# A change to a kernel

A Trainium2 kernel in raw Bass. Each change is traced through the code before it is run; then its result is given, and at the end why.

## The inputs

From the reference program:

~~~python
D_MODEL = 1024
BATCH = 1
SEQ = 512
DEPTH = 1
DEC_BATCH = 8
DEC_SEQ = 4
PAST_LEN = 4096
PAGE_SIZE = 128
CHUNK = 128
D_A = D_MODEL
H_A = 4
DH_A = D_A // H_A
D_RNN = D_MODEL
H_B = 8
BLK_B = D_RNN // H_B
CONV_W = 4
LRU_C = 8.0
N_GROUPS = 4
E_PER_GROUP = 8
N_EXPERTS = N_GROUPS * E_PER_GROUP
D_EXPERT = 256
TOP_K_INNER = 2
EPS = 1e-6
D_IN = 2 * D_A + D_RNN + 2 * D_MODEL
SPLITS = (D_A, 2 * D_A, 2 * D_A + D_RNN, 2 * D_A + D_RNN + D_MODEL)
kernel_name = 'hybrid_gmlp_rglru_hmoe_step'
_drawn_inputs = setup_inputs
def setup_inputs(seed: int = 0) -> dict:
    key = jax.random.key(seed)
    ks = jax.random.split(key, 32)
    f32 = jnp.float32
    nrm = lambda k, shape, scale: jax.random.normal(k, shape, f32) * scale
    a_c = jax.random.uniform(ks[10], (DEPTH, D_RNN), f32, 0.9, 0.999)
    a0 = a_c ** (1.0 / LRU_C)
    return {
        'x_prompt': nrm(ks[0], (BATCH, SEQ, D_MODEL), 1.0),
        'x_sample': nrm(ks[1], (DEC_BATCH, DEC_SEQ, D_MODEL), 1.0),
        'state_lru_h': nrm(ks[2], (DEPTH, DEC_BATCH, D_RNN), 0.5),
        'state_conv': nrm(ks[3], (DEPTH, DEC_BATCH, CONV_W - 1, D_RNN), 1.0),
        'norm1': 1.0 + nrm(ks[4], (DEPTH, D_MODEL), 0.05),
        'w_in': nrm(ks[5], (DEPTH, D_MODEL, D_IN), D_MODEL ** -0.5),
        'ln_g': 1.0 + nrm(ks[6], (DEPTH, D_A), 0.05),
        'ln_b': nrm(ks[7], (DEPTH, D_A), 0.05),
        'w_s': nrm(ks[8], (DEPTH, H_A, CHUNK, CHUNK), CHUNK ** -0.5),
        'b_s': 1.0 + nrm(ks[9], (DEPTH, H_A, CHUNK), 0.1),
        'conv_w': nrm(ks[11], (DEPTH, CONV_W, D_RNN), CONV_W ** -0.5),
        'conv_b': nrm(ks[12], (DEPTH, D_RNN), 0.02),
        'lru_lambda': jnp.log(a0) - jnp.log1p(-a0),
        'w_rg_a': nrm(ks[13], (DEPTH, H_B, BLK_B, BLK_B), BLK_B ** -0.5),
        'b_rg_a': nrm(ks[14], (DEPTH, H_B, BLK_B), 0.02),
        'w_rg_x': nrm(ks[15], (DEPTH, H_B, BLK_B, BLK_B), BLK_B ** -0.5),
        'b_rg_x': nrm(ks[16], (DEPTH, H_B, BLK_B), 0.02),
        'w_out': nrm(ks[17], (DEPTH, D_MODEL, D_MODEL), D_MODEL ** -0.5),
        'norm2': 1.0 + nrm(ks[18], (DEPTH, D_MODEL), 0.05),
        'w_route_group': nrm(ks[19], (DEPTH, D_MODEL, N_GROUPS), D_MODEL ** -0.5),
        'b_route_group': nrm(ks[20], (DEPTH, N_GROUPS), 0.01),
        'w_route_expert': nrm(ks[21], (DEPTH, D_MODEL, N_EXPERTS), D_MODEL ** -0.5),
        'b_route_expert': nrm(ks[22], (DEPTH, N_EXPERTS), 0.01),
        'w_gate': nrm(ks[23], (DEPTH, N_EXPERTS, D_MODEL, D_EXPERT), D_MODEL ** -0.5),
        'w_up': nrm(ks[24], (DEPTH, N_EXPERTS, D_MODEL, D_EXPERT), D_MODEL ** -0.5),
        'w_down': nrm(ks[25], (DEPTH, N_EXPERTS, D_EXPERT, D_MODEL), D_EXPERT ** -0.5),
        'norm_f': 1.0 + nrm(ks[26], (D_MODEL,), 0.05),
    }
def setup_inputs(seed=0):
    import zlib
    import numpy as np
    out = dict(_drawn_inputs(seed))
    spreads = {}
    factors = {'b_rg_a': 5.34, 'b_rg_x': 5.368, 'b_route_group': 8.0, 'b_route_expert': 3.867}
    for name, (base, spread) in spreads.items():
        noise = np.random.default_rng([zlib.crc32(name.encode()), seed]).standard_normal(out[name].shape)
        drawn = base * np.exp(spread * noise) if base else spread * noise
        out[name] = __import__('jax').numpy.asarray(drawn.astype(out[name].dtype))
    for name, factor in factors.items():
        out[name] = (out[name] * factor).astype(out[name].dtype)
    return out
~~~

## The kernel

This version passes the check below. Parts that the changes do not touch are left out, as marked.

~~~python
from contextlib import ExitStack
import concourse.bass as bass
from concourse import mybir
P = 128
D = 1024
KT = D // P
SEQ = 512
NT = SEQ // P
DB, DS = 8, 4
S = DB * DS
TA = SEQ + S
TILES = NT + 1
HEADS = 4
TAPS = 4
NG, EG = 4, 8
NE = NG * EG
NL = NG + NE
FE = 256
CAP = 64
PAIRS = NE // 2
MAXCHUNK = -(-TA // CAP)
EXTRA = 2 * TA // CAP
HEAD = 12
TAIL = PAIRS - HEAD
XC_ = EXTRA + TAIL
EPS = 1e-6
UNITS_V, UNITS_J, UNITS_O = 8, 32, 8
O_FIRST = UNITS_V + UNITS_J
STEPS = O_FIRST + 2 * UNITS_O
POS = (0, 1, 3, 4, 2)
ORDER_A = ((0, 0), (0, 1), (0, 2), (1, 0), (0, 3), (1, 1), (1, 2), (1, 3))
EARLY = range(O_FIRST + 2, O_FIRST + 5)
TILE_AT = (0, 1, 4, 2, 3)
GROUP_A, GROUP_B = (0, 3), (3, 5)
RAW = 4
OUTC = 36
LENGTHS = (0, 1, 2, 3, NT)
READ = (1, 0, 2, NT - 1)
(C_G1, C_W0, C_CB, C_LAM, C_BA, C_BX, C_H0, C_ST, C_G2, C_LG, C_LB) = (0, 1, 5, 6, 7, 8, 9, 17, 41, 42, 43)
NCH = 44
NOWHERE = 4096.0
ODD = 1024.0
MASKED = 1e30
FIRST = 1
# ... lines 45 to 49 left out
ALU = mybir.AluOpType
ACT = mybir.ActivationFunctionType
AX = mybir.AxisListType.X
GELU_K = 0.7978845608028654
GELU_C = 0.044715
class Steps:
    def __init__(self, eng, sem):
        self.eng, self.sem, self.base, self.n = eng, sem, 0, 0
    def then(self, ins):
        self.n += 1
        ins.then_inc(self.sem, 1)
        self.eng.wait_ge(self.sem, self.base + self.n)
    def mark(self, ins):
        self.n += 1
        ins.then_inc(self.sem, 1)
        return self.base + self.n
    def upto(self, count):
        self.eng.wait_ge(self.sem, count)
    def enter(self, i, per, first=0):
        self.start, self.per = self.base + self.n - first * per, per
        self.base, self.n = self.start + i * per, 0
    def leave(self, times):
        assert self.n == self.per, (self.n, self.per)
        self.base, self.n = self.start + times * self.per, 0
def build(nc, x, wmix, wgate, chan, wst, bs, rows, wr, br, wmoe, y, vp, vs, st):
    xnd = nc.dram_tensor("xnd", (TA, D), F32, kind="Internal").ap()
    ytok = nc.dram_tensor("ytok", (2 * TA, D), F32, kind="Internal").ap()
    def at(name, offset, shape, dt=F32):
        return nc.alloc_sbuf_tensor_at(name, shape, dt, offset=BASE + offset)
    K = 1024
    BASE = -(-nc.sbuf_base // 64) * 64
    GU = KT * 512
    EW = GU + 2 * D
# ... lines 83 to 87 left out
    R_V = 162 * K
# ... lines 89 to 91 left out
    XRW = 3 + SEQ + DB * 7
    (XC, A, TR, TI, M, U, U1, GA) = [at(n, R_V + i * tw, [P, TA]) for i, n in
                                     enumerate(("xc", "a", "tr", "ti", "m", "u", "u1", "ga"))]
    XR = at("xr", R_V + 8 * tw, [P, XRW])
    R_M = 98 * K
# ... lines 97 to 105 left out
    R_W = 130 * K
# ... lines 107 to 111 left out
    R_T = R_W + 8 * K
# ... lines 113 to 122 left out
    R_E = R_W + 16 * K
# ... lines 124 to 130 left out
    def small(name, shape, dt=F32):
        size = 4
        for n in shape[1:]:
            size *= n
        t = at(name, top[0], shape, dt)
        top[0] += -(-size // 32) * 32
        return t
    ch = small("ch", [P, KT, NCH])
    ident = small("ident", [P, P])
# ... lines 140 to 158 left out
    xn2T = at("xn2T", late, [P, KT, 2 * P])
# ... lines 160 to 167 left out
    tok_at = at("tok_at", late, [P, TA])
    wlast = at("wlast", late + 2176, [P, TA])
    wtmp = at("wtmp", late + 4352, [P, TA])
    slot_at = at("slot_at", late + 6528, [P, 2])
    dgt = at("dgt", late + 6784, [P, 2, P])
    stk = at("stk", late + 7808, [3 * S, S])
    ms = small("ms", [P, KT, S])
    sp = small("sp", [P, 512])
    xsT = small("xsT", [P, KT, S])
    so = small("so", [P, KT, OUTC])
    wrt = small("wrt", [P, KT, NL])
    brt = small("brt", [P, NL])
    ss = small("ss", [P, TILES])
    rstd = small("rstd", [P, TILES])
    ssa = small("ssa", [P, TILES])
    lg = small("lg", [P, TILES, NL])
    r4 = small("r4", [P, TILES, NG])
    oh = small("oh", [P, TILES, NG])
    r1 = small("r1", [P, 8, TILES])
    key = small("key", [P, TILES, NE])
    ohe = small("ohe", [P, 2, TILES, NE])
    mcnt = small("mcnt", [P, TILES, NE], BF16)
    cum = small("cum", [P, TILES + 1, NE], BF16)
    onesb = small("onesb", [P, P], BF16)
    upperb = small("upperb", [P, P], BF16)
# ... lines 193 to 217 left out
    WH, WL = (wh[:, 0, :], wh[:, 1, :], wh2[:]), (wl[:, 0, :], wl[:, 1, :], wl2[:])
    assert BASE + top[0] <= nc.sbuf_usable_end, top[0] / K
    with ExitStack() as ctx:
        ps = ctx.enter_context(nc.psum_tensor("ps", [P, 8, 512], F32))
        def sem(name):
            return ctx.enter_context(nc.semaphore(name))
# ... lines 224 to 283 left out
        merged = sem("merged")
        x1_ready = sem("x1_ready")
        n2_ms = sem("n2_ms")
        n2_sq = sem("n2_sq")
        n2_rt = sem("n2_rt")
        xn2_ready = sem("xn2_ready")
        xn2T_mm = sem("xn2T_mm")
        xT2_sb = [sem("xT2_act"), sem("xT2_dve")]
        rows_mm = sem("rows_mm")
        last_tile = sem("last_tile")
        xT2_mm = sem("xT2_mm")
        lg_mm = sem("lg_mm")
        ex_in = sem("ex_in")
        ex_out = sem("ex_out")
        cnt_in = sem("cnt_in")
        rank_mm = sem("rank_mm")
        pos_ready = sem("pos_ready")
        tab_mm = sem("tab_mm")
        tab_ready = sem("tab_ready")
        rsk_ready = sem("rsk_ready")
        rt_mm = sem("rt_mm")
        rt_ready = sem("rt_ready")
        total_mm = sem("total_mm")
        posx_ready = sem("posx_ready")
        tabx_mm = sem("tabx_mm")
# ... lines 309 to 337 left out
        block = ctx.enter_context(nc.Block())
        def rowsof(t):
            return S if t == NT else P
        xp_tiles = [x[t * P:t * P + rowsof(t), :] for t in range(TILES)]
        y_tiles = [y[t * P:t * P + rowsof(t), :] for t in range(TILES)]
        NCONST = 16 * 8
        def v_banks(half):
            return ([0, 1, 2, 3], 4, 6) if half == 0 else ([5, 7, 0, 1], 2, 3)
        O_BANKS = ((0, 1), (2, 5))
        O_ROWS = (6, 7)
        def unit_at(n):
            half, u = ORDER_A[n - O_FIRST] if n < O_FIRST + UNITS_O else divmod(n - O_FIRST - UNITS_O, 4)
            return O_FIRST + ORDER_A.index((half, u))
        TB = (5, 7, 4, 6, 5, 7, 4, 6)
        PARTS = ((0, GU // 2), (GU // 2, GU), (GU, EW))
        LAST_GU = ((GU // 2, 3 * GU // 4), (3 * GU // 4, GU))
        LAST_DOWN = ((GU, GU + D), (GU + D, EW))
        ZB = (4, 5, 2, 3)
        LAST_BANK = (4, 2, 6)
        SAMPLE_BANK = 2
        PE_TILE, PE_BANK = NT - 1, 0
        LGB, TABB, TOTB, WARMB = (3, 3, 3, 3, 1), 0, 5, 2
        RKB = {GROUP_A: 7, GROUP_B: 2}
        def split_at(n):
            return (n - O_FIRST) % 3
        def row(t, m):
            return t.rearrange("p (a n) -> p a n", a=1).broadcast_to([P, m, t.shape[1]])
        def lg_at(p):
            return ps[0:rowsof(TILE_AT[p]), LGB[p], p * NL:(p + 1) * NL]
        @block.sync
        def _(sp_):
            e = sp_
            def tile_in(t):
                e.dma_start(xt[0:rowsof(t), t, :], xp_tiles[t]).then_inc(x_in[t], 16)
            def unit_in(n):
                e.dma_start(raw[:, n, :, :], wmix[n]).then_inc(raw_in[n], 16)
# ... lines 374 to 385 left out
            e.dma_start(bsh[:], bs.broadcast_to([P, HEADS * P]).rearrange("p (h t) -> p h t", h=HEADS)).then_inc(const_in, 16)
            e.dma_start(wrt[:], wr).then_inc(const_in, 16)
            e.dma_start(brt[:], br.broadcast_to([P, NL])).then_inc(const_in, 16)
            e.wait_ge(masks, 1)
            for b in range(DB):
# ... lines 391 to 396 left out
            def expert(q, s, n):
                for part in range(3):
                    expert_part(q, s, n, part)
            def expert_part(q, s, n, part):
                lo, hi = PARTS[part]
                e.dma_start(wslot[q][s][:, lo:hi], wmoe[n][:, lo:hi]).then_inc(part_in[part][q][s], 16)
            def next_units(j):
                for p in range(4):
                    e.wait_ge(lo_ready, j * 4 + (8 + p + 1))
                    e.sem_inc(held, 1)
                    e.wait_ge(sproj, j + 1)
                    e.sem_inc(held, 1)
                    e.dma_start(raw[:, p, :, :], wmix[bass.ds(j * 4 + (12 + p), 1)].rearrange("a p k c -> (a p) k c")).then_inc(raw_in[p], 16)
# ... lines 410 to 416 left out
            def step_in(n):
                e.wait_ge(lo_ready, n - 3)
                if n < O_FIRST + UNITS_O + RAW:
                    e.wait_ge(rows_mm, UNITS_V // 2 + (1, 1, 2, 3, 2, 3, 4, 4)[n - O_FIRST - RAW])
                e.dma_start(raw[:, n % RAW, :, :], wmix[unit_at(n)]).then_inc(raw_in[n % RAW], 16)
            def residual_in(p):
                t = TILE_AT[p]
                e.dma_start(x1[0:rowsof(t), t, :], xp_tiles[t]).then_inc(xres_in[p >= GROUP_B[0]], 16)
            def row_out(p, count):
                t = TILE_AT[p]
                e.wait_ge(x1_ready, count)
                e.dma_start(xnd[t * P:t * P + rowsof(t), :], x1[0:rowsof(t), t, :]).then_inc(xn_stored, 16)
            step_in(44)
            step_in(45)
# ... lines 431 to 454 left out
            expert_part(2, 1, 5, 0)
            def refill(q, count, number):
                for part, used in enumerate((gu_half, gu_mm, pair_mm)):
                    lo, hi = PARTS[part]
                    e.wait_ge(used, count)
                    e.sem_inc(held, 1)
                    for s in range(2):
                        e.dma_start(wslot[q][s][:, lo:hi], wmoe[bass.ds(number + s, 1), :, lo:hi].rearrange(
                            "a p c -> (a p) c")).then_inc(part_in[part][q][s], 16)
# ... lines 464 to 467 left out
            nx = e.value_load(nxi[0:1, 0:1], min_val=0, max_val=EXTRA)
            def further(count, m):
                ex = e.value_load(nxi[0:1, bass.ds(m + 1, 1)], min_val=0, max_val=NE - 1)
                for part, used in enumerate((gu_half, gu_mm, pair_mm)):
                    lo, hi = PARTS[part]
                    e.wait_ge(used, count)
                    e.sem_inc(held, 1)
                    e.dma_start(wslot[0][0][:, lo:hi], wmoe[bass.ds(ex, 1), :, lo:hi].rearrange(
                        "a p c -> (a p) c")).then_inc(part_in[part][0][0], 16)
# ... lines 477 to 483 left out
            refill(0, nx + HEAD, 2 * HEAD + 4)
            def last_half(lo, hi, signals):
                for s in range(2):
                    e.dma_start(wslot[1][s][:, lo:hi], wmoe[NE - 2 + s][:, lo:hi]).then_inc(signals[s], 16)
            e.wait_ge(gu_half, nx + (HEAD + 1))
            e.sem_inc(held, 1)
# ... lines 490 to 517 left out
        def _(g):
# ... lines 519 to 552 left out
            def gather_at(offsets):
                g.indirect_dma_start(
                    out=xg[:, :], out_offset=None, in_=xnd,
                    in_offset=bass.IndirectOffsetOnAxis(ap=offsets, axis=0),
                    bounds_check=TA - 1, oob_is_err=False).then_inc(xg_in, 16)
            def gather(table, column, count):
                g.tensor_copy(colg[:], table[:, 0, column]).then_inc(colg_copied, 1)
                g.wait_ge(colg_copied, count)
                g.sem_inc(held, 1)
                gather_at(colg[:, 0:1])
            def scatter_at(offsets):
                g.indirect_dma_start(
                    out=ytok, out_offset=bass.IndirectOffsetOnAxis(ap=offsets, axis=0),
                    in_=yo[:, :], in_offset=None, bounds_check=2 * TA - 1, oob_is_err=False).then_inc(y_out, 16)
            def scatter(table, column, count):
                g.wait_ge(yo_sb, FIRST + count)
                g.sem_inc(held, 1)
                g.tensor_copy(coly[:], table[:, 1, column]).then_inc(coly_copied, 1)
                g.wait_ge(coly_copied, count)
                g.sem_inc(held, 1)
                scatter_at(coly[:, 0:1])
# ... lines 574 to 601 left out
        def _(a):
            own = Steps(a, act_s)
            for first_one in (sproj_sb, xr_ev, u_ev, ga_ev, gates_ev, yo_sb, hT_sb):
                a.sem_inc(first_one, FIRST)
            def split_hi(n, slot, hslot, count):
                a.wait_ge(raw_in[slot], count)
                if n is not None and n >= 2:
                    a.wait_ge(unit_done, n - 1)
                a.activation(WH[hslot], raw[:, slot, :, :].rearrange("p k c -> p (k c)"),
                             ACT.Copy).then_inc(hi_ready, 1)
            a.wait_ge(ss_ready, 1)
            own.then(a.activation(rstd[:], ss[:], ACT.Sqrt))
            def x_hi(t):
                for b in range(2):
                    a.wait_ge(xT_ready, 2 * t + b + 1)
                    a.activation(xh[:, 4 * b:4 * b + 4, t * P:(t + 1) * P],
                                 ps[:, TB[2 * t + b], :].rearrange("p (k c) -> p k c", k=4), ACT.Copy).then_inc(xh_ready, 1)
            for t in range(TILES):
                r = rowsof(t)
# ... lines 621 to 632 left out
            for half in range(2):
                banks, sbank, fbank = v_banks(half)
                c = slice(half * 512, half * 512 + 512)
                for u in range(4):
                    n = half * 4 + u
                    a.wait_ge(unit_done, n + 1)
                    if n == UNITS_V - 1:
                        a.activation(sp[:], ps[:, sbank, :], ACT.Copy).then_inc(vsum, 1)
                    split_hi(n + 2, (n + 2) % RAW, n % 2, 16 * ((n + 2) // RAW + 1))
                    if n == 4:
                        a.wait_ge(vfold, 1)
                        a.activation(v[0:S, NT, 0:512], ps[0:S, v_banks(0)[2], :], ACT.Gelu_apprx_tanh).then_inc(v_gelu, 1)
                if half == 0:
                    a.activation(sp[:], ps[:, sbank, :], ACT.Copy).then_inc(vsum, 1)
                for t in range(NT):
                    a.activation(v[:, t, c], ps[:, banks[t], :], ACT.Gelu_apprx_tanh).then_inc(v_gelu, 1)
# ... lines 649 to 652 left out
            with a.Fori(0, KT) as j:
                smp = lambda t: t[:, SEQ:TA]
                def raw_count(extra):
                    return j * 16 + 16 * (2 + extra + 1)
                a.wait_ge(sproj, j + 1)
                a.wait_ge(sproj_T, FIRST + j)
                a.activation(sp[:], ps[:, 6, :], ACT.Copy).then_inc(sproj_sb, 1)
                a.wait_ge(unit_done, j * 4 + 9)
                split_hi(None, 2, 0, raw_count(0))
                a.wait_ge(conv_done, FIRST + j)
                a.activation(XR[:, 3:3 + SEQ], ps[:, 0, :], ACT.Copy).then_inc(xr_ev, 1)
                a.wait_ge(sproj_T, FIRST + j + 1)
                a.activation(sq[:].rearrange("p u s -> p (u s)"), ps[:, 7, 0:4 * S], ACT.Copy).then_inc(sq_sb, 1)
                a.wait_ge(sq_sb, j + 1)
                a.activation(XR[:, 3 + SEQ:XRW].rearrange("p (b s) -> p b s", b=DB)[:, :, 3:7],
                             sq[:, 0, :].rearrange("p (b s) -> p b s", b=DB), ACT.Copy).then_inc(xr_ev, 1)
                a.wait_ge(unit_done, j * 4 + 10)
                split_hi(None, 3, 1, raw_count(0))
                a.wait_ge(ya_done, FIRST + j)
                a.activation(U[:, 0:SEQ], ps[:, 1, :], ACT.Copy).then_inc(u_ev, 1)
                a.activation(smp(U), sq[:, 1, :], ACT.Copy).then_inc(u_ev, 1)
                a.wait_ge(u_ev, FIRST + j * 2 + 2)
                a.activation(U1[:], U[:], ACT.Square).then_inc(u_sq, 1)
# ... lines 676 to 697 left out
                a.wait_ge(m_poly, j + 1)
                a.activation(M[:], M[:], ACT.Sqrt).then_inc(m_sqrt, 1)
            def squares(h, p, count):
                t = TILE_AT[p]
                r = rowsof(t)
                a.wait_ge(x1_ready, count)
                a.wait_ge(n2_sq, count - 1)
                a.activation(junk2[0:r, 0:512], x1[0:r, t, h * 512:h * 512 + 512], ACT.Square,
                             accum_out=(ssa, ss)[h][0:r, p:p + 1]).then_inc(n2_sq, 1)
            def xT2_copy(count, k):
                a.wait_ge(xT2_mm, count)
                a.activation(xn2T[:, k:k + 2, :], ps[:, 6, :].rearrange("p (k c) -> p k c", k=2), ACT.Copy).then_inc(xT2_sb[0], 1)
            for m in range(2 * UNITS_O):
                n = O_FIRST + m
                a.wait_ge(unit_done, n)
                if m in (5, 8):
                    if m == 8:
                        a.wait_ge(vfold, 3)
                    a.activation(sp[:], ps[:, O_ROWS[m // 8], :], ACT.Copy).then_inc(vsum, 1)
                if n + 2 < STEPS:
                    split_hi(None, (n + 2) % RAW, split_at(n + 2), 16 * ((n + 2) // RAW + 1))
                if m == 5:
                    a.wait_ge(so_ready, 1)
                    squares(0, 0, 1)
                    squares(0, 1, 2)
                if m == 6:
                    squares(0, 2, 3)
                if m == 7:
# ... lines 726 to 733 left out
                    a.activation(rstd[:, 0:3], ss[:, 0:3], ACT.Sqrt).then_inc(n2_rt, 1)
                if m == 12:
                    squares(0, 3, 7)
                    squares(0, 4, 8)
                if m == 13:
                    xT2_copy(6, 0)
            squares(1, 3, 9)
            a.wait_ge(xT2_mm, 8)
            a.activation(xn2T[:, 4:KT, 0:P], ps[:, 6, :].rearrange("p (k c) -> p k c", k=4), ACT.Copy).then_inc(xT2_sb[0], 1)
            squares(1, 4, 10)
            a.wait_ge(n2_ms, 3)
            a.activation(rstd[:, 3:5], ss[:, 3:5], ACT.Sqrt).then_inc(n2_rt, 1)
            for cleared in (xg, yo):
                a.activation(cleared[:], x1[:, 0, :], ACT.Copy, scale=0.0).then_inc(zeroed, 1)
            a.wait_ge(ex_in, 2)
            a.activation(r4[:], r4[:], ACT.Exp).then_inc(ex_out, 1)
            a.wait_ge(ex_in, 3)
            a.activation(r1[:, 3, :], r1[:, 2, :], ACT.Exp).then_inc(ex_out, 1)
            def expert_pass(G, scale):
                a.activation(warm[:], ones[:, 0:1], ACT.Silu)
                a.wait_ge(gu_mm, G + 1)
                a.activation(hs[:], ps[:, 2, 0:FE], ACT.Silu, scale=scale).then_inc(silu_done, 1)
                a.wait_ge(hT_mm, G + 1)
                a.activation(hT[:].rearrange("p f c -> p (f c)"), ps[:, 3, 0:2 * P], ACT.Copy).then_inc(hT_sb, 1)
                a.wait_ge(pair_mm, G + 1)
                a.wait_ge(y_out, G * 16 + 16)
                a.activation(yo[:], ps[:, 6:8, :].rearrange("p b c -> p (b c)"), ACT.Copy).then_inc(yo_sb, 1)
            a.wait_ge(rt_ready, 1)
            expert_pass(0, rt[:, 0:1])
# ... lines 763 to 771 left out
            for n, t in enumerate(LENGTHS):
# ... lines 773 to 782 left out
                a.wait_ge(n2_sq, 2 * TILES + n)
                a.activation(junk3[0:r, :], rows_, ACT.Square, accum_out=ss[0:r, t:t + 1]).then_inc(n2_sq, 1)
                a.wait_ge(n2_sq, 2 * TILES + n + 1)
                a.activation(rstd[0:r, t:t + 1], ss[0:r, t:t + 1], ACT.Sqrt, scale=1.0 / D, bias=eps[0:r, :]).then_inc(fin_sq, 1)
        @block.vector
        def _(d):
            own = Steps(d, dve_s)
            for first_one in (conv_done, ya_done, merged, xgT_sb, hm_ready):
                d.sem_inc(first_one, FIRST)
            def split_lo(hslot, slot, count):
                d.wait_ge(hi_ready, count)
                d.tensor_tensor(WL[hslot], raw[:, slot, :, :].rearrange("p k c -> p (k c)"),
                                WH[hslot].bitcast(F32), ALU.subtract).then_inc(lo_ready, 1)
            d.memset(ss[:], float(D)).then_inc(ss_ready, 1)
            def x_lo(t):
                for b in range(2):
                    d.wait_ge(xh_ready, 2 * t + b + 1)
                    part = slice(4 * b, 4 * b + 4), slice(t * P, t * P + P)
                    d.tensor_tensor(xl[:, part[0], part[1]], ps[:, TB[2 * t + b], :].rearrange("p (k c) -> p k c", k=4),
                                    xh[:, part[0], part[1]].bitcast(F32), ALU.subtract).then_inc(xl_ready, 1)
# ... lines 803 to 844 left out
            def bc(t, n):
                return t.rearrange("p (t a) -> p t a", a=1).broadcast_to([P, t.shape[1], n])
            def router_constants():
# ... lines 848 to 853 left out
                for w in range(0, 4, 2):
                    d.tensor_scalar(place[:, :, :, w], block, float(8 * w), None, ALU.add)
                    own.then(d.tensor_scalar(turn[:], block[:, :, 0], 2.0, float(8 * w + 15), ALU.mult, ALU.add))
                    own.then(d.scalar_tensor_tensor(out=place[:, :, :, w + 1], in0=block, scalar=-1.0,
                                                    in1=bc(turn[:], 8), op0=ALU.mult, op1=ALU.add))
                own.then(d.tensor_scalar(slots[:, CAP:P], slots[:, CAP:P], ODD - CAP, None, ALU.add))
                own.then(d.reduce_sum(r1[:, 7, 0:1], upper[:], axis=AX))
                for y_ in range(2):
                    for s in range(2):
                        for p in range(TILES):
                            d.tensor_scalar(tokv[:, y_, s, p:p + 1], r1[:, 7, 0:1], 1.0,
                                            NOWHERE - (P - 1) - TILE_AT[p] * P - y_ * s * TA, ALU.mult, ALU.add)
                own.then(d.memset(mcnt[:], 0.0))
                d.tensor_copy(onesb[:], ones[:])
                own.then(d.tensor_copy(upperb[:], upper[:]))
                tv = tokv[:].rearrange("p y s t -> p (y s t)")
                hi_ = tokc[:, 0].rearrange("p y s t -> p (y s t)")
                own.then(d.tensor_copy(hi_, tv))
                own.then(d.tensor_tensor(tokc[:, 1].rearrange("p y s t -> p (y s t)"), tv, hi_, ALU.subtract))
                own.then(d.tensor_tensor(wrt[:], wrt[:], ch[:, :, C_G2:C_G2 + 1].broadcast_to([P, KT, NL]), ALU.mult))
                d.memset(eps[:], EPS)
                d.memset(ssa[:], float(D) / 2).then_inc(so_ready, 1)
            own.then(d.memset(bnag[:], 1.0))
            for n in range(UNITS_V):
                split_lo(n % 2, (n + 2) % RAW, n + 3)
# ... lines 879 to 901 left out
            def early_lo(n):
                split_lo(split_at(n), n % RAW, n + 1)
# ... lines 904 to 998 left out
            channel(KT - 1, True)
            def add_rows(half, p, bank):
                t = TILE_AT[p]
                c = slice(half * 512, half * 512 + 512)
                r = rowsof(t)
                d.scalar_tensor_tensor(out=x1[0:r, t, c], in0=ps[0:r, bank, :], scalar=0.5, in1=x1[0:r, t, c],
                                       op0=ALU.mult, op1=ALU.add).then_inc(x1_ready, 1)
            def xT2_copy(count, bank, k):
                d.wait_ge(xT2_mm, count)
                d.tensor_copy(xn2T[:, k:k + 2, :], ps[:, bank, :].rearrange("p (k c) -> p k c", k=2)).then_inc(xT2_sb[1], 1)
            def bc2(t, n):
                return t.rearrange("p s (t a) -> p s t a", a=1).broadcast_to([P, t.shape[1], t.shape[2], n])
            def first_max(out, keys, a, b, maxv, n, compare):
                own.then(d.reduce_max(maxv, keys, axis=AX))
                for p in range(a, b):
                    i = d.scalar_tensor_tensor(out=out[:, p - a, :], in0=keys[:, p - a, :], scalar=maxv[:, p - a:p - a + 1],
                                               in1=first[:, 0:n], op0=ALU.is_ge, op1=ALU.mult)
                    (own.then if p == b - 1 else own.mark)(i)
                own.then(d.reduce_max(r1[:, 1, a:b], out, axis=AX))
                own.then(d.tensor_tensor(out, out, bc(r1[:, 1, a:b], n), compare))
            def route_groups(a, b):
                for p in range(a, b):
                    r = rowsof(TILE_AT[p])
                    i = d.scalar_tensor_tensor(out=lg[0:r, p, :], in0=lg_at(p), scalar=rstd[0:r, p:p + 1], in1=brt[0:r, :],
                                               op0=ALU.mult, op1=ALU.add)
                    (own.then if p == b - 1 else own.mark)(i)
                first_max(oh[:, a:b, :], lg[:, a:b, 0:NG], a, b, r1[:, 0, a:b], NG, ALU.not_equal)
                d.tensor_tensor(r4[:, a:b, :], lg[:, a:b, 0:NG], bc(r1[:, 0, a:b], NG), ALU.subtract).then_inc(ex_in, 1)
                own.then(d.scalar_tensor_tensor(
                    out=lg[:, a:b, NG:NL].rearrange("p t (g e) -> p t g e", e=EG),
                    in0=oh[:, a:b, :].rearrange("p t (g o) -> p t g o", o=1).broadcast_to([P, b - a, NG, EG]), scalar=-MASKED,
                    in1=lg[:, a:b, NG:NL].rearrange("p t (g e) -> p t g e", e=EG), op0=ALU.mult, op1=ALU.add))
            def route_first(a, b):
                first_max(ohe[:, 0, a:b, :], lg[:, a:b, NG:NL], a, b, r1[:, 4, a:b], NE, ALU.is_equal)
                own.then(d.scalar_tensor_tensor(out=key[:, a:b, :], in0=ohe[:, 0, a:b, :], scalar=-2 * MASKED, in1=lg[:, a:b, NG:NL],
                                                op0=ALU.mult, op1=ALU.add))
            def route_second(a, b):
                first_max(ohe[:, 1, a:b, :], key[:, a:b, :], a, b, r1[:, 5, a:b], NE, ALU.is_equal)
# ... lines 1037 to 1050 left out
            def route_columns(a, b):
                pairs = ohe[:, :, a:b, :].rearrange("p s t (e h) -> p s t e h", h=2)
                own.then(d.tensor_tensor(colh[:, :, a:b, :], pairs[:, :, :, :, 0], pairs[:, :, :, :, 1], ALU.add))
                for part in range(2):
                    for y_ in range(2):
                        d.tensor_tensor(toks[:, part, :, a:b, y_, :], colh[:, :, a:b, :],
                                        bc2(tokc[:, part, y_, :, a:b], PAIRS), ALU.mult).then_inc(pos_ready, 1)
            def rstd_parts(a, b):
                own.then(d.tensor_copy(rsp[:, 0, a:b], rstd[:, a:b]))
                own.then(d.tensor_tensor(rsr[:, a:b], rstd[:, a:b], rsp[:, 0, a:b], ALU.subtract))
                own.then(d.tensor_copy(rsp[:, 1, a:b], rsr[:, a:b]))
                own.then(d.tensor_tensor(rsp[:, 2, a:b], rsr[:, a:b], rsp[:, 1, a:b], ALU.subtract))
            def rstd_columns(a, b):
                for part in range(3):
                    d.tensor_tensor(rsk[:, part, :, a:b, :], colh[:, :, a:b, :],
                                    rsp[:, part, a:b].rearrange("p (s t c) -> p s t c", s=1, c=1).broadcast_to([P, 2, b - a, PAIRS]),
                                    ALU.mult).then_inc(rsk_ready, 1)
            def route_ranks(a, b):
                n = b - a
                own.then(d.tensor_tensor(pick[:, :, a:b, :].rearrange("p s t e -> p s (t e)"),
                                         ohe[:, :, a:b, :].rearrange("p s t e -> p s (t e)"),
                                         row(ps[:, RKB[a, b], a * NE:b * NE], 2), ALU.mult))
                own.then(d.reduce_sum(rk[:, :, a:b], pick[:, :, a:b, :], axis=AX))
            def route_slots(a, b, s):
                d.tensor_tensor(posh[:, s, a:b, :], row(slots[:], b - a), bc(rk[:, s, a:b], P), ALU.is_equal).then_inc(pos_ready, 1)
# ... lines 1076 to 1170 left out
            def extra_counts():
                d.wait_ge(total_mm, 1)
                own.then(d.tensor_tensor(c8[:], bc(ps[:, TOTB, 0:NE], nck), row(caps[:], NE), ALU.is_gt))
                own.then(d.reduce_sum(xcnt[:, 0, :], c8[:], axis=AX))
                own.then(d.tensor_tensor_scan(xcnt[:, 1, :], ones[:, 0:NE], xcnt[:, 0, :], 0.0, ALU.mult, ALU.add))
                own.then(d.tensor_tensor(xcnt[:, 2, :], xcnt[:, 1, :], xcnt[:, 0, :], ALU.subtract))
                own.then(d.tensor_copy(nxi[0:1, 0:1], xcnt[0:1, 1, NE - 1:NE]))
                own.then(d.tensor_tensor(key17[0:1], xcnt[0:1, 1:2, :].broadcast_to([1, EXTRA, NE]),
                                         iota[0:1, 0:EXTRA].rearrange("p (m a) -> p m a", a=1).broadcast_to([1, EXTRA, NE]), ALU.is_le))
                own.then(d.reduce_sum(cnt17[0:1, :], key17[0:1], axis=AX))
                d.tensor_copy(nxi[0:1, 1:1 + EXTRA], cnt17[0:1, :]).then_inc(nx_ready, 1)
# ... lines 1182 to 1207 left out
            def rows_bank(b):
                k = slice(b * 4, b * 4 + 4)
                return d.tensor_tensor(xgT[:, k, :], ps[:, b, :].rearrange("p (k c) -> p k c", c=P),
                                       ch[:, k, C_G2:C_G2 + 1].broadcast_to([P, 4, P]), ALU.mult)
            def rows_T(G):
                d.wait_ge(xgT_half, G + 1)
                rows_bank(0).then_inc(rows_half, 1)
                d.wait_ge(xgT_mm, FIRST + G + 1)
                rows_bank(1).then_inc(xgT_sb, 1)
            def extra_columns():
                d.wait_ge(tabx_mm, 1)
                own.then(d.tensor_copy(rtx[:, 0:EXTRA], ps[:, 4, 2 * EXTRA:3 * EXTRA]))
                own.then(d.tensor_scalar(idxx[:, :, 0:EXTRA], ps[:, 4, 0:2 * EXTRA].rearrange("p (y c) -> p y c", y=2), -1.0, NOWHERE,
                                         ALU.mult, ALU.add))
                d.wait_ge(nx_ready, 1)
                nx = d.value_load(nxi[0:1, 0:1], min_val=0, max_val=EXTRA)
                d.tensor_copy(idxx[:, :, bass.ds(nx, TAIL)], idx[:, :, HEAD:PAIRS]).then_inc(extra_ready, 1)
                d.tensor_copy(rtx[:, bass.ds(nx, TAIL)], rt[:, HEAD:PAIRS]).then_inc(extra_ready, 1)
                d.wait_ge(extra_ready, 2)
                return nx
            def gated(G, scale):
                d.wait_ge(silu_done, G + 1)
                d.scalar_tensor_tensor(out=hm[:], in0=ps[:, 2, FE:2 * FE], scalar=scale, in1=hs[:],
                                       op0=ALU.mult, op1=ALU.mult).then_inc(hm_ready, 1)
# ... lines 1232 to 1265 left out
            def last_sums(t):
                return ps[:, LAST_BANK[t]:LAST_BANK[t] + 2, :].rearrange("p b c -> p (b c)")
            def slot(s, t, rows_):
                d.wait_ge(back_in[t][s], 16)
                return d.scalar_tensor_tensor(out=x1[:, t, :], in0=gy[:, s, t, :], scalar=gate[:, s, POS[t]:POS[t] + 1],
                                              in1=rows_, op0=ALU.mult, op1=ALU.add)
            def combine(t):
                own.then(slot(0, t, x1[:, t, :]))
                own.then(slot(1, t, x1[:, t, :]))
            def add_last(t, count):
                d.wait_ge(last_mm, count)
                d.tensor_tensor(x1[:, t, :], last_sums(t), x1[:, t, :], ALU.add).then_inc(added[t], 1)
            def final(t, rows_):
                r = rowsof(t)
                d.wait_ge(fin_sq, LENGTHS.index(t) + 1)
                own.then(d.reciprocal(rstd[0:r, t:t + 1], rstd[0:r, t:t + 1]))
                d.scalar_tensor_tensor(out=yf[0:r, t, :], in0=rows_, scalar=rstd[0:r, t:t + 1], in1=nf[0:r, :],
                                       op0=ALU.mult, op1=ALU.mult).then_inc(fin_ready, 1)
# ... lines 1284 to 1297 left out
        def _(pe):
            for first_one in (sproj_T, gates_mm, xgT_mm):
                pe.sem_inc(first_one, FIRST)
            def keep_warm(n, bank, of):
                for _ in range(n):
                    pe.matmul(ps[:, bank, :], of[:], row(of[:], 4), start=True, stop=True)
            def product(out, sh, sl, mh_, ml_, start, stop):
                pe.matmul(out, sh, mh_, start=start, stop=False)
                pe.matmul(out, sl, mh_, start=False, stop=False)
                return pe.matmul(out, sh, ml_, start=False, stop=stop)
            def sample_rows(slots_, u, sbank, sts):
                for q in range(4):
                    k = 2 * u - 2 + q
                    from_ = raw[:, slots_[q // 2], :, :].rearrange("p k c -> p (k c)")
                    i = pe.matmul(ps[S * q:S * q + S, sbank, :], sts[:, k, :], from_[:, q % 2 * 512:q % 2 * 512 + 512],
                                  start=k < 4, stop=k >= 4, tile_position=(0, S * q), skip_group_check=True)
                i.then_inc(rows_mm, 1)
            def v_rows(half, before, after_unit):
                banks, sbank, fbank = v_banks(half)
                for u in range(4):
# ... lines 1318 to 1332 left out
                    after_unit(u)
            def fold_rows(bank, count):
                pe.wait_ge(vsum, count)
                pe.matmul(ps[0:S, bank, :], fold[:], sp[:], start=True, stop=True).then_inc(vfold, 1)
            def nothing(*_):
                pass
# ... lines 1339 to 1352 left out
            def v_before0(u, t):
                if u == 0 and t < NT:
                    xT(t + 1)
                    pe.wait_ge(xl_ready, 2 * t + 2)
                    if t == NT - 1:
                        pe.wait_ge(xs_ready, 1)
                if u == 0 and t == NT:
                    pe.wait_ge(xl_ready, 2 * NT)
                    pe.wait_ge(masks, 6)
                    pe.matmul(ps[:, 7, :], ones[:], wsT[:].rearrange("p h t -> p (h t)"), start=True, stop=True).then_inc(rs_mm, 1)
# ... lines 1363 to 1366 left out
            def v_before(u, t):
                if u == 0 and t == 1:
                    pe.wait_ge(bt_ready, KT)
                if u == 0 and t == 2:
                    pe.wait_ge(v_gelu, 1)
                if u == 0 and t == 3:
                    pe.wait_ge(v_gelu, 2)
                if u == 0 and t == NT:
                    pe.wait_ge(v_gelu, 3)
            def v_after(u):
                if u == 0:
                    fold_rows(v_banks(0)[2], 1)
# ... lines 1379 to 1458 left out
            def a_before(half, u):
                pe.wait_ge(merged, FIRST + 2 * u + 2)
                if half == 0:
                    if u == 0:
                        pe.wait_ge(xr_ev, FIRST + KT * 2)
                        pe.wait_ge(u_ev, FIRST + KT * 2)
                    if u == 1:
                        pe.wait_ge(sproj_sb, FIRST + KT)
                elif u == 0:
                    pe.wait_ge(ga_ev, FIRST + KT * 2)
                    pe.wait_ge(gates_ev, FIRST + KT * 4)
            def b_before(half, u):
                if u == 0:
                    pe.wait_ge(x1_ready, (2, 5)[half])
            def x1T(bank, where):
                for i, (t, k) in enumerate(where):
                    l = pe.transpose(ps[:, bank, i * P:(i + 1) * P], x1[:, t, k * P:(k + 1) * P], ident[:])
                l.then_inc(xT2_mm, 1)
            def logits(p, i, ks):
                for k in ks:
                    l = pe.matmul(lg_at(p), xn2T[:, k, i * P:(i + 1) * P], wrt[:, k, :], start=k == 0, stop=k == KT - 1,
                                  skip_group_check=True)
                return l
            def rank_terms(bank, a, b, moving, stationary, start, stop):
                return pe.matmul(ps[:, bank, a * NE:b * NE], stationary[:], moving, start=start, stop=stop, skip_group_check=True)
            def both(tiles, ks):
                return [(t, k) for k in ks for t in tiles]
            for m in range(UNITS_O):
                o_unit(O_FIRST + m, 0, *ORDER_A[m], a_before)
                if m == 5:
                    fold_rows(4, 3)
                if m == 6:
                    pe.wait_ge(x1_ready, 2)
                    x1T(6, both((0, 1), (0, 1)))
                    pe.wait_ge(x1_ready, 3)
                    x1T(4, both((0, 1), (2, 3)))
            for m in range(UNITS_O, 2 * UNITS_O):
# ... lines 1496 to 1498 left out
                    pe.wait_ge(xT2_sb[0], 1)
                    x1T(6, both((0, 1), (4, 5)))
                    pe.wait_ge(xT2_sb[1], 1)
                    fold_rows(4, 4)
                    x1T(7, both((0, 1), (6, 7)))
                if m == 9:
                    pe.wait_ge(x1_ready, 6)
                    for k in range(KT):
                        l = pe.transpose(ps[:, 4, k * S:(k + 1) * S], x1[0:S, NT, k * P:(k + 1) * P], ident[0:S, 0:S])
                    l.then_inc(xT2_mm, 1)
                    pe.wait_ge(xT2_sb[0], 2)
                    pe.wait_ge(xT2_sb[1], 2)
                    logits(0, 0, range(KT))
                    logits(1, 1, range(KT))
                if m == 10:
                    pe.wait_ge(xT2_sb[1], 3)
                    for k in range(KT):
                        l = pe.matmul(lg_at(2), xsT[:, k, :], wrt[:, k, :], start=k == 0, stop=k == KT - 1,
                                      skip_group_check=True)
                    l.then_inc(lg_mm, 1)
                if m == 12:
                    pe.wait_ge(x1_ready, 8)
                    x1T(6, both((2, 3), (0, 1)))
                    x1T(4, both((2, 3), (2, 3)))
                if m == 14:
                    pe.wait_ge(xT2_sb[0], 3)
                    pe.wait_ge(xT2_sb[1], 4)
                    logits(3, 0, range(4))
                    logits(4, 1, range(4))
            pe.wait_ge(x1_ready, 9)
            x1T(6, [(2, k) for k in range(4, KT)])
            pe.wait_ge(cnt_in, 1)
            rank_terms(RKB[GROUP_A], *GROUP_A, cum[:, 0:3, :].rearrange("p t e -> p (t e)"), onesb, True, False)
            rank_terms(RKB[GROUP_A], *GROUP_A, mcnt[:, 0:3, :].rearrange("p t e -> p (t e)"), upperb, False, True).then_inc(rank_mm, 1)
            pe.wait_ge(x1_ready, 10)
            x1T(4, [(3, k) for k in range(4, KT)])
            pe.wait_ge(xT2_sb[0], 4)
            logits(3, 0, range(4, KT))
            pe.wait_ge(xT2_sb[1], 5)
            logits(4, 1, range(4, KT)).then_inc(lg_mm, 1)
            rank_terms(RKB[GROUP_B], *GROUP_B, cum[:, 3:4, :].broadcast_to([P, 2, NE]), onesb, True, False)
            keep_warm(4, TOTB, ones)
            pe.wait_ge(cnt_in, 2)
            rank_terms(RKB[GROUP_B], 4, 5, mcnt[:, 3, :], onesb, False, False)
            rank_terms(RKB[GROUP_B], *GROUP_B, mcnt[:, 3:5, :].rearrange("p t e -> p (t e)"), upperb, False, True).then_inc(rank_mm, 1)
            def table(a, b, s, start, stop):
                for p in range(a, b):
                    r = rowsof(TILE_AT[p])
                    for part in range(2):
                        l = pe.matmul(ps[:, TABB, 0:2 * PAIRS], posh[0:r, s, p, :],
                                      toks[0:r, part, s, p].rearrange("p y c -> p (y c)"),
                                      start=start and p == a and part == 0, stop=stop and p == b - 1 and part == 1,
                                      skip_group_check=True)
                return l
# ... lines 1553 to 1558 left out
            pe.wait_ge(pos_ready, 12)
            table(*GROUP_B, 1, False, True).then_inc(tab_mm, 1)
            keep_warm(1, TOTB, ones)
            pe.wait_ge(rsk_ready, 6)
# ... lines 1563 to 1587 left out
            def transposes(G):
                pe.wait_ge(xg_in, G * 16 + 16)
                pe.wait_ge(xgT_sb, FIRST + G)
                for c in range(KT):
                    l = pe.transpose(ps[:, c // 4, (c % 4) * P:(c % 4 + 1) * P], xg[:, c * P:(c + 1) * P], ident[:])
                    if c == 3:
                        l.then_inc(xgT_half, 1)
                l.then_inc(xgT_mm, 1)
            def tile_half(h, stationary, rows_, start, stop):
                return pe.matmul(ps[:, PE_BANK + h, :], stationary, rows_, start=start, stop=stop)
            def tile_terms(stationary, rows_, stop):
                for h in range(2):
                    l = tile_half(h, stationary, rows_[:, h * 512:h * 512 + 512], False, stop)
                return l
            def sample_terms(stationary, rows_, start, stop):
                for h in range(2):
                    l = pe.matmul(ps[0:S, SAMPLE_BANK + h, :], stationary, rows_[:, h * 512:h * 512 + 512], start=start, stop=stop)
                return l
            def last_terms(t, stationary, rows_, start, stop):
                for h in range(2):
                    l = pe.matmul(ps[:, LAST_BANK[t] + h, :], stationary, rows_[:, h * 512:h * 512 + 512], start=start, stop=stop)
                return l
# ... lines 1610 to 1680 left out
            def last_rows(t):
                last_terms(t, wlast[:, t * P:(t + 1) * P], yo, t != 0, True).then_inc(last_mm, 1)
# ... lines 1683 to 1697 left out
_INS = ["x", "wmix", "wgate", "chan", "wst", "bs", "rows", "wr", "br", "wmoe"]
_OUTS = [("y", (TA, D)), ("vp", (P, D)), ("vs", (S, D)), ("st", (P, KT, OUTC))]
# ... lines 1700 to 1704 left out
    def token_units(w):
        return w.reshape(4, 2, P, 2, 512).transpose(3, 0, 2, 1, 4).reshape(8, P, KT, P)
# ... lines 1707 to 1725 left out
def kernel(**inputs):
# ... lines 1727 to 1732 left out
    for name in _INS:
        a = _np.ascontiguousarray(laid[name])
        arrays[f"in_{name}"] = a
        args.append(nc.dram_tensor(f"in_{name}", a.shape, mybir.dt.from_np(a.dtype), kind="ExternalInput").ap())
    for name, shape in _OUTS:
        args.append(nc.dram_tensor(f"out_{name}", shape, F32, kind="ExternalOutput").ap())
# ... lines 1739 to 1746 left out
~~~

## The check

Each version is built for the chip and then run in the instruction-level simulator with its race detector on. The run must end, and the outputs must be finite and agree with the reference within bounds. A version can fail by a data race, a semaphore race, a deadlock, NaN or inf, wrong values, a read of memory that it has not written, or a refusal by the build. The simulator fills memory that was never written with NaN and refuses most reads of bytes that still belong to an earlier tile.

## Change 1, to the kernel above

~~~diff
--- before.py
+++ after.py
@@ -177,6 +177,7 @@
     so = small("so", [P, KT, OUTC])
     wrt = small("wrt", [P, KT, NL])
     brt = small("brt", [P, NL])
+    halves2 = small("halves2", [P, NL])
     ss = small("ss", [P, TILES])
     rstd = small("rstd", [P, TILES])
     ssa = small("ssa", [P, TILES])
@@ -293,6 +294,8 @@
         last_tile = sem("last_tile")
         xT2_mm = sem("xT2_mm")
         lg_mm = sem("lg_mm")
+        lgT_mm = sem("lgT_mm")
+        lgT_sb = sem("lgT_sb")
         ex_in = sem("ex_in")
         ex_out = sem("ex_out")
         cnt_in = sem("cnt_in")
@@ -358,6 +361,7 @@
         PE_TILE, PE_BANK = NT - 1, 0
         LGB, TABB, TOTB, WARMB = (3, 3, 3, 3, 1), 0, 5, 2
         RKB = {GROUP_A: 7, GROUP_B: 2}
+        LT_BANK = {GROUP_A: 7, GROUP_B: 0}
         def split_at(n):
             return (n - O_FIRST) % 3
         def row(t, m):
@@ -707,9 +711,16 @@
             def xT2_copy(count, k):
                 a.wait_ge(xT2_mm, count)
                 a.activation(xn2T[:, k:k + 2, :], ps[:, 6, :].rearrange("p (k c) -> p k c", k=2), ACT.Copy).then_inc(xT2_sb[0], 1)
+            def by_tokens(count, bank, lo, hi):
+                a.wait_ge(lgT_mm, count)
+                a.activation(sp[:, lo:hi], ps[:, bank, lo:hi], ACT.Copy).then_inc(lgT_sb, 1)
             for m in range(2 * UNITS_O):
                 n = O_FIRST + m
                 a.wait_ge(unit_done, n)
+                if m == 10:
+                    by_tokens(1, LT_BANK[GROUP_A], 0, 2 * P)
+                if m == 11:
+                    by_tokens(2, LT_BANK[GROUP_A], 2 * P, 2 * P + S)
                 if m in (5, 8):
                     if m == 8:
                         a.wait_ge(vfold, 3)
@@ -743,6 +754,7 @@
             squares(1, 4, 10)
             a.wait_ge(n2_ms, 3)
             a.activation(rstd[:, 3:5], ss[:, 3:5], ACT.Sqrt).then_inc(n2_rt, 1)
+            by_tokens(3, LT_BANK[GROUP_B], 0, 2 * P)
             for cleared in (xg, yo):
                 a.activation(cleared[:], x1[:, 0, :], ACT.Copy, scale=0.0).then_inc(zeroed, 1)
             a.wait_ge(ex_in, 2)
@@ -863,6 +875,7 @@
                         for p in range(TILES):
                             d.tensor_scalar(tokv[:, y_, s, p:p + 1], r1[:, 7, 0:1], 1.0,
                                             NOWHERE - (P - 1) - TILE_AT[p] * P - y_ * s * TA, ALU.mult, ALU.add)
+                d.tensor_tensor(halves2[:], ident[:, 0:NL], ident[:, CAP:CAP + NL], ALU.add)
                 own.then(d.memset(mcnt[:], 0.0))
                 d.tensor_copy(onesb[:], ones[:])
                 own.then(d.tensor_copy(upperb[:], upper[:]))
@@ -1474,11 +1487,14 @@
                 for i, (t, k) in enumerate(where):
                     l = pe.transpose(ps[:, bank, i * P:(i + 1) * P], x1[:, t, k * P:(k + 1) * P], ident[:])
                 l.then_inc(xT2_mm, 1)
-            def logits(p, i, ks):
+            def logits_T(bank, rows_, lo, hi, ks):
                 for k in ks:
-                    l = pe.matmul(lg_at(p), xn2T[:, k, i * P:(i + 1) * P], wrt[:, k, :], start=k == 0, stop=k == KT - 1,
-                                  skip_group_check=True)
+                    h = CAP * (k % 2)
+                    l = pe.matmul(ps[h:h + NL, bank, lo:hi], wrt[:, k, :], rows_[:, k, :], start=k < 2, stop=k >= KT - 2,
+                                  tile_position=(0, h), skip_group_check=True)
                 return l
+            def logits(p, lo):
+                return pe.matmul(lg_at(p), sp[:, lo:lo + rowsof(TILE_AT[p])], halves2[:], start=True, stop=True, skip_group_check=True)
             def rank_terms(bank, a, b, moving, stationary, start, stop):
                 return pe.matmul(ps[:, bank, a * NE:b * NE], stationary[:], moving, start=start, stop=stop, skip_group_check=True)
             def both(tiles, ks):
@@ -1508,14 +1524,15 @@
                     l.then_inc(xT2_mm, 1)
                     pe.wait_ge(xT2_sb[0], 2)
                     pe.wait_ge(xT2_sb[1], 2)
-                    logits(0, 0, range(KT))
-                    logits(1, 1, range(KT))
+                    logits_T(LT_BANK[GROUP_A], xn2T, 0, 2 * P, range(KT)).then_inc(lgT_mm, 1)
                 if m == 10:
                     pe.wait_ge(xT2_sb[1], 3)
-                    for k in range(KT):
-                        l = pe.matmul(lg_at(2), xsT[:, k, :], wrt[:, k, :], start=k == 0, stop=k == KT - 1,
-                                      skip_group_check=True)
-                    l.then_inc(lg_mm, 1)
+                    pe.wait_ge(lgT_sb, 1)
+                    logits_T(LT_BANK[GROUP_A], xsT, 2 * P, 2 * P + S, range(KT)).then_inc(lgT_mm, 1)
+                    logits(0, 0)
+                    logits(1, P)
+                    pe.wait_ge(lgT_sb, 2)
+                    logits(2, 2 * P).then_inc(lg_mm, 1)
                 if m == 12:
                     pe.wait_ge(x1_ready, 8)
                     x1T(6, both((2, 3), (0, 1)))
@@ -1523,8 +1540,7 @@
                 if m == 14:
                     pe.wait_ge(xT2_sb[0], 3)
                     pe.wait_ge(xT2_sb[1], 4)
-                    logits(3, 0, range(4))
-                    logits(4, 1, range(4))
+                    logits_T(LT_BANK[GROUP_B], xn2T, 0, 2 * P, range(4))
             pe.wait_ge(x1_ready, 9)
             x1T(6, [(2, k) for k in range(4, KT)])
             pe.wait_ge(cnt_in, 1)
@@ -1533,10 +1549,13 @@
             pe.wait_ge(x1_ready, 10)
             x1T(4, [(3, k) for k in range(4, KT)])
             pe.wait_ge(xT2_sb[0], 4)
-            logits(3, 0, range(4, KT))
+            logits_T(LT_BANK[GROUP_B], xn2T[:, :, 0:P], 0, P, range(4, KT))
             pe.wait_ge(xT2_sb[1], 5)
-            logits(4, 1, range(4, KT)).then_inc(lg_mm, 1)
+            logits_T(LT_BANK[GROUP_B], xn2T[:, :, P:2 * P], P, 2 * P, range(4, KT)).then_inc(lgT_mm, 1)
             rank_terms(RKB[GROUP_B], *GROUP_B, cum[:, 3:4, :].broadcast_to([P, 2, NE]), onesb, True, False)
+            pe.wait_ge(lgT_sb, 3)
+            logits(3, 0)
+            logits(4, P).then_inc(lg_mm, 1)
             keep_warm(4, TOTB, ones)
             pe.wait_ge(cnt_in, 2)
             rank_terms(RKB[GROUP_B], 4, 5, mcnt[:, 3, :], onesb, False, False)
~~~

### Trace

1. The hunks in order:
- `halves2` [P, 36] fp32 is added to the small area.
- Semaphores `lgT_mm` and `lgT_sb` are added.
- `LT_BANK` is added: bank 7 for group A, bank 0 for group B.
- ScalarE gains `by_tokens`, which copies PSUM to `sp`. It is called at the top of m == 10 and m == 11, and after the second `rstd` square root.
- VectorE writes `halves2` from `ident`.
- TensorE's `logits` splits into `logits_T` (router columns on partitions, banks 7 and 0) and a folding `logits` (banks 3 and 1).
- The call sites at m == 9, 10, 14 and in the tail change, with the `lg_mm` increments moved onto the folding products.

2. Shapes of `logits_T`. `h = CAP * (k % 2)` gives 0, 64, 0, 64 and so on. The output is `ps[0:36]` or `ps[64:100]`, and `tile_position=(0, h)` matches the output's start partition. 36 columns fit a 64-column tile at 0 and at 64. N is 256, 32 or 128, at most 512. Stationary and moving are both fp32 in SBUF with K = 128. The operands are legal.

3. Do the `start` flags clear each other? By the Trainium skill on PSUM, a first matmul clears bits over the bank × the quadrants that it writes. k = 0 covers quadrants 0 and 1; k = 1 covers quadrants 2 and 3. `start=k < 2` therefore starts each half once, and k = 2, 4, 6 and 3, 5, 7 add. `stop=k >= KT - 2` ends both. No clear crosses halves.

4. Group B's chain is open from m == 14 to the tail in bank 0, columns 0:256. Between are the o units at m = 14 or 15, `x1T` in banks 6 and 4, and ranks of group A in bank 7. Does an o unit write bank 0? `O_BANKS` is ((0, 1), (2, 5)), and `b_before` waits x1_ready 2 for half 0 and 5 for half 1, which fits half 0 in banks 0 and 1 and half 1 in 2 and 5. `o_unit` itself is left out. m = 12 to 15 are half 1. The `x1_ready` 8 wait at m == 12 covers the half-0 additions, which drained banks 0 and 1. The tail's k = 4..7 products, first on 0:128 and then on 128:256, find the bits set and add.

5. Which bytes does `by_tokens` read beyond the written rows? It takes all 128 partitions, including 36..63 and 100..127. In bank 7 those hold `x1T(7, both((0, 1), (6, 7)))`, four full 128×128 transposes, so columns 0:288 are written and finite. In bank 0 they hold half-0 sums. The `halves2` rows must be zero there: `ident[:, 0:36]` has ones in rows 0..35, and `ident[:, 64:100]` has ones in rows 64..99. The other rows are zero, and finite × 0 adds nothing. Row c and row 64 + c both go to column c, so the even and odd k sums are added correctly.

6. `halves2` before its first read. The add is the VectorE instruction before `own.then(d.memset(mcnt[:], 0.0))`; VectorE is strict FIFO, and that increment comes behind it. The same function ends with `so_ready`, ScalarE waits for it at m == 5, and PE reads at m == 10 behind lgT_sb 1. Ordered. `ident` was used by PE transposes whose results VectorE subtracted in `x_lo`; where `router_constants` stands among these is partly left out. No later writer of `ident` is printed.

7. Bank 7 at m == 9. Before `logits_T`, PE waits `xT2_sb[1] >= 2`. VectorE's copies by `xT2_mm` count are 2 (bank 4) and 4 (bank 7), so 2 means that bank 7 is drained. ScalarE's earlier read of bank 7 into `sp` at m == 8 precedes `fold_rows(4, 4)`, which waits `vsum`. No collision.

8. Overwriting `sp`. `by_tokens(1)` writes 0:256 after lgT_mm 1, set by a matmul behind `fold_rows(4, 4)`. By the Trainium skill on TensorE, matmuls complete in program order, so the fold has read `sp`. `by_tokens(2)` writes 256:288, disjoint from what `logits(0, 0)` and `logits(1, P)` read. `by_tokens(3)` rewrites 0:256 after lgT_mm 3, behind those two products. Ordered.

9. Banks between ScalarE and PE. At m == 10 PE waits lgT_sb 1 before writing samples into bank 7, so the first copy has ended. It waits lgT_sb 2 before `logits(2, 2 * P)`, so bank 7 is quiet before group A's ranks. In the tail, lgT_sb 3 precedes `logits(3, 0)` and any later `table` write into bank 0. Bank 3 gets `logits(3, 0)` after `cnt_in` 1, hence after VectorE's group A work on the first logits. The three one-shot `start=True` products in bank 3 use disjoint columns; cleared bits leave data intact.

10. Counts: `lgT_mm` gets 1 at m == 9, 2 at m == 10 and 3 in the tail. `lgT_sb` gets 1, 2, 3 from ScalarE in order. Each wait has a single producer. `lg_mm` still gets two increments.

11. Can it deadlock? ScalarE at m == 10 waits lgT_mm 1 before `split_hi` of unit 52. PE gives it after `o_unit` 9, needing x1_ready 6, xT2_sb[0] 2 and xT2_sb[1] 2. xT2_sb[0] 2 comes from ScalarE's copy of `xT2_mm` 3, in left-out lines between m == 7 and m == 12. PE posts `xT2_mm` 3 after unit m = 8, so iteration 9 can serve it; in iteration 10's body it would lock. The printed lines do not settle this.

12. At m == 11 ScalarE waits lgT_mm 2, before `split_hi` of unit 53. PE needs xT2_sb[1] 3, VectorE's `xsT` copy of `xT2_mm` 5, posted in PE's m == 9 block. VectorE's loop is left out. A copy placed before its `split_lo` of unit 53 is safe, and behind it would lock. PE's own m == 10 wait makes the earlier place natural. PE's wait for lgT_sb 2 follows unit 10 if the omitted `o_unit` call opens the iteration; ScalarE's iteration 11 then gets its `unit_done`.

13. Tail: `by_tokens(3)` stands after n2_ms 3. VectorE must give that before it waits lg_mm 2. `route_groups` needs `rstd` as its scalar, so the mean squares should come before; the line is left out. lgT_mm 3 needs xT2_sb[0] 4, issued by ScalarE earlier, and xT2_sb[1] 5. PE waits for `cnt_in` 1 ahead of this, as before.

14. Contents: positions 0, 1 are tiles 0, 1 in `xn2T` columns 0:128 and 128:256; position 2 is `xsT`; positions 3, 4 are tiles 2, 3. `sp[:, lo:lo + rowsof(...)]` as stationary returns tokens to partitions, 32 for samples. `xn2T` is rewritten only after `xT2_mm` 6, behind m == 9's reads. `halves2` adds 160 bytes per partition; the total cannot be formed.

15. The forecast is a pass. The riskiest new access is the full-height read of bank 7 into `sp`, closed by the xT2_sb[1] 2 wait, the four full transposes and the zero rows of `halves2`. The residual risk is a deadlock from ScalarE's waits ahead of `split_hi`, if a hidden copy sits one iteration late.

Verdict before the run: it passes the check (chance of passing: 77 in 100).

### Result

The version passed the check. It also gave the right result on a Trainium2 chip.

## Why change 1 passed

A near version failed with a data race:

~~~text
PsumBankConflict: PSUM bank conflict (core 0): Activation READ(ps) and the earlier PE WRITE(ps) both use PSUM bank 3, partitions 0-31, and nothing orders them: the earlier instruction is PE instruction #1383 and engine Activation is only synchronized with PE instructions through #1381.
Prior Instruction I-3364 :  PE Matmult out=[dt.float32@ps_set+1572:[[4096, 128], [1, 36]]] in=[dt.float32@halves2_138_set:[[36, 128], [1, 36]], dt.float32@sp_133_set+128:[[512, 128], [1, 128]]] start_tensor_calc=True stop_tensor_calc=True tile_size=(128, 128) tile_position=(0, 0) 
[cut]
~~~

From that version to this one (the hunks that bear on the fault; 3 others are left out):

~~~diff
--- before.py
+++ after.py
@@ -362,5 +362,5 @@
         LGB, TABB, TOTB, WARMB = (3, 3, 3, 3, 1), 0, 5, 2
         RKB = {GROUP_A: 7, GROUP_B: 2}
-        LT_BANK, LT = 3, 160
+        LT_BANK = {GROUP_A: 7, GROUP_B: 0}
         def split_at(n):
             return (n - O_FIRST) % 3
@@ -712,14 +712,14 @@
                 a.wait_ge(xT2_mm, count)
                 a.activation(xn2T[:, k:k + 2, :], ps[:, 6, :].rearrange("p (k c) -> p k c", k=2), ACT.Copy).then_inc(xT2_sb[0], 1)
-            def by_tokens(count, lo, hi):
+            def by_tokens(count, bank, lo, hi):
                 a.wait_ge(lgT_mm, count)
-                a.activation(sp[:, lo:hi], ps[:, LT_BANK, LT + lo:LT + hi], ACT.Copy).then_inc(lgT_sb, 1)
+                a.activation(sp[:, lo:hi], ps[:, bank, lo:hi], ACT.Copy).then_inc(lgT_sb, 1)
             for m in range(2 * UNITS_O):
                 n = O_FIRST + m
                 a.wait_ge(unit_done, n)
                 if m == 10:
-                    by_tokens(1, 0, 2 * P)
+                    by_tokens(1, LT_BANK[GROUP_A], 0, 2 * P)
                 if m == 11:
-                    by_tokens(2, 2 * P, 2 * P + S)
+                    by_tokens(2, LT_BANK[GROUP_A], 2 * P, 2 * P + S)
                 if m in (5, 8):
                     if m == 8:
@@ -1488,8 +1488,8 @@
                     l = pe.transpose(ps[:, bank, i * P:(i + 1) * P], x1[:, t, k * P:(k + 1) * P], ident[:])
                 l.then_inc(xT2_mm, 1)
-            def logits_T(rows_, lo, hi, ks):
+            def logits_T(bank, rows_, lo, hi, ks):
                 for k in ks:
                     h = CAP * (k % 2)
-                    l = pe.matmul(ps[h:h + NL, LT_BANK, LT + lo:LT + hi], wrt[:, k, :], rows_[:, k, :], start=k < 2, stop=k >= KT - 2,
+                    l = pe.matmul(ps[h:h + NL, bank, lo:hi], wrt[:, k, :], rows_[:, k, :], start=k < 2, stop=k >= KT - 2,
                                   tile_position=(0, h), skip_group_check=True)
                 return l
@@ -1525,9 +1525,9 @@
                     pe.wait_ge(xT2_sb[0], 2)
                     pe.wait_ge(xT2_sb[1], 2)
-                    logits_T(xn2T, 0, 2 * P, range(KT)).then_inc(lgT_mm, 1)
+                    logits_T(LT_BANK[GROUP_A], xn2T, 0, 2 * P, range(KT)).then_inc(lgT_mm, 1)
                 if m == 10:
                     pe.wait_ge(xT2_sb[1], 3)
-                    logits_T(xsT, 2 * P, 2 * P + S, range(KT)).then_inc(lgT_mm, 1)
                     pe.wait_ge(lgT_sb, 1)
+                    logits_T(LT_BANK[GROUP_A], xsT, 2 * P, 2 * P + S, range(KT)).then_inc(lgT_mm, 1)
                     logits(0, 0)
                     logits(1, P)
~~~

The riskiest place is `m == 10`. After the sample products raise `lgT_mm` to 2, ScalarE may run `by_tokens(2, ...)` while PE goes on to `logits(0, 0)` and `logits(1, P)`. Nothing orders that read with those two writes. In this version they use different banks: the read is in bank 7 (`LT_BANK = {GROUP_A: 7, GROUP_B: 0}`), and the folds go to bank 3 through `LGB`.

The near version had `LT_BANK, LT = 3, 160`, so all of them met in bank 3. The message names a PE write at +1572, which is 3 × 512 + 36, with `sp` at +128: `logits(1, P)`. The Activation side is not named; it is likely the read of `by_tokens(2, ...)`, whose wait reaches only PE #1381, two before #1383. Disjoint columns did not help. The Trainium skill on PSUM states the rule by bank and 32-partition quadrant, and the message agrees (bank 3, partitions 0-31).

With `pe.wait_ge(lgT_sb, 1)` moved ahead of the sample `logits_T`, that wait also covers a second pair, PE writing columns 256:288 of bank 7 against ScalarE's read of 0:256, which `pe.wait_ge(xT2_sb[1], 3)` already orders through VectorE's `split_lo` of unit 52. A version with these products in bank 7 and that wait left behind them was not run. `pe.wait_ge(lgT_sb, 2)` guards only `logits(2, 2 * P)` and the later bank 7 ranks.

The trace in hindsight. The forecast was right. Step 9 carries the case: it puts the first copy's end before the sample products in bank 7. It never sets the `by_tokens(2, ...)` read beside `logits(0, 0)` and `logits(1, P)`, the pair that only the split between banks 7 and 3 makes safe, and step 15 ranks another access as riskiest.

Step 9 is false in "The three one-shot `start=True` products in bank 3": `LGB` puts positions 0 to 3 there, so there are four.

Steps 4, 11, 12 and 13 rested on left-out lines (`o_unit`, the ScalarE lines between `m == 7` and `m == 12`, VectorE's loop, the mean squares). The pass settles that none of their doubts holds in the version run.

To carry over. When a product in PSUM is copied out by ScalarE and folded back by PE, list every PE write that may run during each copy and compare bank and quadrant, not columns; where nothing orders the pair, the banks or the quadrants must differ.
